# A change to a kernel

A Trainium2 kernel in Tile. Each change is traced through the code before it is run; then its result is given, and at the end why.

## The inputs

From the reference program:

~~~python
D_MODEL = 1024
BATCH = 1
SEQ = 1024
DEPTH = 2
DEC_BATCH = 8
DEC_SEQ = 4
PAST_LEN = 4096
PAGE_SIZE = 128
HEAD_DIM = 128
N_DIL_HEADS = 4
DIL_GROUPS = ((128, 1), (512, 4), (2048, 16))
N_GROUPS = len(DIL_GROUPS)
DIL_SPAN = 128
ATT_WIDTH = N_DIL_HEADS * HEAD_DIM
N_CROSS_HEADS = 4
CROSS_WIDTH = N_CROSS_HEADS * HEAD_DIM
N_MEM = 256
ROT_DIM = HEAD_DIM // 4
ROPE_THETA = 500000.0
S5_WIDTH = ATT_WIDTH
S5_GROUP = 16
S5_GROUPS = S5_WIDTH // S5_GROUP
S5_STATE = 64
D_FF = 2816
CONV_W = 3
BLOCK = 128
EPS = 1e-6
NEG = -1e30
N_A_LAYERS = (DEPTH + 1) // 2
N_B_LAYERS = DEPTH // 2
QKV_WIDTH = 3 * N_GROUPS * ATT_WIDTH
IN_A = QKV_WIDTH + CROSS_WIDTH
IN_B = S5_WIDTH + CROSS_WIDTH
MIX_OUT = ATT_WIDTH + CROSS_WIDTH
SCALE = HEAD_DIM ** -0.5
kernel_name = 'dilated_s5_hybrid_decode_step'
~~~

The reference program's inputs, by name, type and shape:

~~~text
x_prompt: float32 [1, 1024, 1024]
x_sample: float32 [8, 4, 1024]
cache_win0_kv: float32 [1, 8, 128, 2, 4, 128]
cache_win1_kv: float32 [1, 8, 512, 2, 4, 128]
cache_win2_kv: float32 [1, 8, 2048, 2, 4, 128]
cache_mem_kv: float32 [2, 8, 256, 2, 4, 128]
state_s5: float32 [1, 8, 2, 32, 64]
state_ffn_conv: float32 [2, 8, 2, 5632]
mem_prompt: float32 [1, 256, 1024]
g_mix: float32 [2, 1024]
g_ffn: float32 [2, 1024]
w_in_a: float32 [1, 1024, 5120]
g_q_dil: float32 [1, 3, 128]
g_k_dil: float32 [1, 3, 128]
w_in_b: float32 [1, 1024, 1024]
s5_lam_re: float32 [1, 32, 64]
s5_lam_im: float32 [1, 32, 64]
s5_log_dt: float32 [1, 32]
s5_b_re: float32 [1, 32, 64, 16]
s5_b_im: float32 [1, 32, 64, 16]
s5_c_re: float32 [1, 32, 16, 64]
s5_c_im: float32 [1, 32, 16, 64]
s5_d: float32 [1, 32, 16]
w_glu: float32 [1, 512, 512]
b_glu: float32 [1, 512]
g_mem: float32 [2, 1024]
w_mem_kv: float32 [2, 1024, 1024]
g_q_cross: float32 [2, 128]
g_k_cross: float32 [2, 128]
w_out: float32 [2, 1024, 1024]
w_up: float32 [2, 1024, 5632]
conv_w: float32 [2, 3, 5632]
conv_b: float32 [2, 5632]
w_down: float32 [2, 2816, 1024]
~~~

## The kernel

This version passes the check below. Parts that the changes do not touch are left out, as marked.

~~~python
import math
from collections import deque
from contextlib import ExitStack
import numpy as np
import concourse.bass as bass
import concourse.tile as tile
from concourse import mybir
F32 = mybir.dt.float32
F32R = mybir.dt.float32r
I32 = mybir.dt.int32
AF = mybir.ActivationFunctionType
ALU = mybir.AluOpType
AX = mybir.AxisListType
P = 128
# ... lines 15 to 52 left out
    same = (i[:, None] // 64) == (i[None, :] // 64)
# ... lines 54 to 94 left out
        self.dma, self.written, self.used, self.rings, self.held = {}, {}, {}, {}, set()
# ... lines 96 to 146 left out
                cost = 0.107 if turn else max(n * 4 / 2400 + 0.008, 0.107) + 0.03 if wide else max(n / 2400, 0.025) + 0.0025
            elif eng == "scalar":
                vecs = sum(hasattr(kw.get(x), "tensor") for x in ("scale", "bias", "accum_out"))
                cost = (0.051 if src.space == bass.MemoryType.PSUM else 0.094) + n * 0.833e-3 + 0.0935 * vecs
            elif eng == "gpsimd":
                cost = 0.147 + n * 2.105e-3
            else:
                k = max(n, src.free_size()) if op.startswith("reduce") else n
                vecs = any(hasattr(kw.get(x), "tensor") for x in ("scalar", "scalar1", "scalar2"))
                fast = op == "tensor_scalar" and all(a.space != bass.MemoryType.PSUM for a in ins + outs)
                cost = 0.065 + 0.065 * vecs + k * 1.04e-3 * (6 if op == "reciprocal" else 0.5 if fast else 1)
            end = self.t[eng] = start + cost
        for o in outs:
            lo, hi = self.span(o)
            w = self.written.setdefault(o.tensor.name, [])
            w[:] = [x for x in w if not (lo <= x[0] and x[1] <= hi)] + [(lo, hi, end, eng if op != "dma_start" else "dma")]
        for a in ins + outs:
            self.used[a.tensor.name] = max(self.used.get(a.tensor.name, 0.0), end)
class MeterEngine:
    OPS = ("matmul", "transpose", "dma_start", "activation", "copy", "square", "memset", "tensor_copy", "tensor_tensor",
           "tensor_scalar", "scalar_tensor_tensor", "tensor_tensor_scan", "tensor_tensor_reduce", "reduce_max", "reduce_sum", "reciprocal")
    def __init__(self, meter, name, engine):
        self.meter, self.name, self.engine = meter, name, engine
    def __getattr__(self, op):
        f = getattr(self.engine, op)
        if op not in self.OPS:
            return f
        def call(*args, **kw):
            self.meter.note(self.name, op, args, kw)
            return f(*args, **kw)
        return call
class Lane:
    def __init__(self):
        self.q, self.gate = deque(), ()
    def append(self, g):
        self.q.append(g)
    def __len__(self):
        return len(self.q)
    def step(self):
        try:
            g = next(self.q[0])
            self.gate = g if isinstance(g, tuple) else () if g is None else (g,)
        except StopIteration:
            self.q.popleft()
            self.gate = ()
    def has(self, what):
        return bool(self.gate) and self.gate[0] is what
    def side(self):
        return self.has(DVE) or self.has(ACT)
DVE, ACT, WAIT = "vector", "scalar", "wait"
class Kernel:
    def __init__(self, ctx, tc, I, O, dbg=None):
        self.m = Meter(tc.nc)
        self.tc, self.nc, self.I, self.O = tc, self.m, I, O
        self.cp = ctx.enter_context(tc.tile_pool(name="cp", bufs=1))
        self.sb = ctx.enter_context(tc.tile_pool(name="sb", bufs=1))
        self.dr = ctx.enter_context(tc.tile_pool(name="dr", bufs=1, space=bass.MemoryType.DRAM))
        self.psd = ctx.enter_context(tc.tile_pool(name="psd", bufs=PD, space=bass.MemoryType.PSUM))
        self.psm = ctx.enter_context(tc.tile_pool(name="psm", bufs=PM, space=bass.MemoryType.PSUM))
        self.uid = 0
        self.lanes = [Lane() for _ in range(14)]
        self.bulk = deque()
        self.bulk_at, self.bulk_on = 80.0, True
        self.xsp = [None] * 8
        self.wplan, self.wraw, self.wsp = [], {}, {}
        self.wi, self.wdeep, self.wlate = 0, 2, {}
        self.idle = False
    def _t(self, tag, shape, dt, bufs):
        self.uid += 1
        return self.sb.tile(list(shape), dt, tag=tag, name=f"{tag}{self.uid}", bufs=bufs)
    def A(self, shape=(P, 4, NT), dt=F32R):
        return self._t("A", shape, dt, 4)
# ... lines 219 to 231 stand in the diff
            t = self.psd.tile(list(shape), F32, tag="d", name=f"pd{self.uid}")
            self.m.bank("d", PD, t, hold)
        else:
            t = self.psm.tile(list(shape), F32, tag="m", name=f"pm{self.uid}")
            self.m.bank("m", PM, t, hold)
        return t
    def pd(self):
        while self.m.taken("d"):
            self.pump(True)
        self.uid += 1
        t = self.psd.tile([P, 512], F32, tag="d", name=f"pd{self.uid}")
        self.m.bank("d", PD, t)
        return t
    def c(self, name, lo=0, hi=None):
        o, w = COFF[name]
        return self.const[:, o + lo:o + (w if hi is None else hi)]
    def gate(self, lane):
        if lane.has(WAIT):
            return math.inf
        if lane.side():
            first = self.m.t[lane.gate[0]]
        else:
            first = self.m.bank_free("m", PM) if self.m.taken("m") < PM - 1 else math.inf
            if self.idle and self.m.taken("d") < PD - 1:
                first = min(first, self.m.bank_free("d", PD))
        return max(first, self.due(lane))
    def due(self, lane):
        return self.m.ready(lane.gate[lane.side():], lane.gate[0] if lane.side() else "tensor") if not lane.has(WAIT) else math.inf
    def pump(self, force=False):
        now, moved = self.m.t["tensor"] + 0.1, False
        self.wtick(now)
        for lane in sorted((x for x in self.lanes if len(x)), key=lambda x: (x is self.lanes[2], self.due(x))):
            if len(lane) and lane.has(WAIT):
                lane.step()
                moved |= not lane.has(WAIT)
            for _ in range(4):
                if not len(lane) or self.gate(lane) > now + 0.6 * (lane is self.lanes[2]):
                    break
                side = lane.side()
                lane.step()
                moved = True
                if not side:
                    break
        if force and not moved:
            lanes = [x for x in self.lanes if len(x)]
            if lanes:
                min(lanes, key=lambda x: (self.gate(x), x in self.lanes[0:3:2], self.due(x))).step()
        if self.bulk and self.bulk_on and now > self.bulk_at:
            self.bulk_at = now + 24.0
            o, i = self.bulk.popleft()
            self.nc.sync.dma_start(out=o, in_=i)
    def rest(self, n):
        for _ in range(n):
            yield
    def drain(self, *which):
        self.until(lambda: not any(len(self.lanes[i]) for i in (which or range(len(self.lanes)))))
    def until(self, done):
        self.idle = True
        while not done():
            self.pump(True)
        self.idle = False
    def wload(self, i):
        if i >= len(self.wplan) or i in self.wraw or i in self.wsp:
            return
        aps = self.wplan[i]
        if not isinstance(aps, list):
            aps = [aps]
        raw, k = self.B((P, sum(a.shape[1] for a in aps)) + tuple(aps[0].shape[2:])) if len(aps[0].shape) > 2 else self.B(aps[0].shape), 0
        for a in aps:
            self.nc.sync.dma_start(out=raw[:, k:k + a.shape[1]], in_=a)
            k += a.shape[1]
        self.wraw[i] = raw
    def whigh(self, i):
        raw = self.wraw.pop(i)
        hi, lo = self.B(raw.shape, F32R), self.B(raw.shape, F32R)
# ... lines 307 to 309 left out
    def wlow(self, i, eng=None):
        hi, lo = self.wsp[i]
        (eng or self.nc.vector).tensor_tensor(out=lo, in0=self.wlate.pop(i), in1=hi.bitcast(F32), op=ALU.subtract)
# ... lines 313 to 338 left out
        mm(ps, wh, ah, start=start, stop=False)
        mm(ps, wh, al, start=False, stop=False)
        mm(ps, wl, ah, start=False, stop=stop)
    def dense(self, kt, wat, aat, cgs=CG, along=False):
        if along:
            ps = [self.pd() for _ in cgs]
# ... lines 345 to 360 left out
        ps = self.dense(kt, lambda k: (hi[:, k, :], lo[:, k, :]), aat, cgs, along)
        self.pump()
        return ps
    def rstd_small(self, ssq, shape, inv_n, n=P):
        nc = self.nc
        v, t = (self.T(shape)[:n] for _ in range(2))
        b = self.T(shape, I32)[:n]
        r = self.T(shape)[:n]
        stt = nc.vector.scalar_tensor_tensor
# ... lines 370 to 372 left out
        for _ in range(3):
            nc.vector.tensor_tensor(out=t, in0=y, in1=y, op=ALU.mult)
            stt(out=t, in0=t, scalar=-0.5, in1=v, op0=ALU.mult, op1=ALU.mult)
            stt(out=r, in0=t, scalar=1.5, in1=y, op0=ALU.add, op1=ALU.mult)
# ... lines 377 to 380 left out
    def rowcast(self, ap1d, n=P):
        return ap1d.unsqueeze(0).to_broadcast([n, ap1d.shape[0]])
    def setup(self):
        nc, I = self.nc, self.I
# ... lines 385 to 389 left out
        nc, I = self.nc, self.I
# ... lines 391 to 396 left out
        ps = self.pm()
# ... lines 398 to 414 left out
    def mem_load(self):
        mt = [self.B((P, D)) for _ in range(2)]
# ... lines 417 to 419 left out
    def mem_prep(self, l, mt):
# ... lines 421 to 424 left out
        else:
            b = [self.B((P, 4, 256), F32R) for _ in range(4)]
            hl = self.memhl = lambda j, k: b[j * 2 + k // 4][:, k % 4, :]
        for k in range(8):
# ... lines 429 to 434 left out
            nc.vector.scalar_tensor_tensor(out=hl(1, k), in0=ps, scalar=self.g_mem(l, k), in1=hl(0, k).bitcast(F32), op0=ALU.mult, op1=ALU.subtract)
    def mem_norm(self, mt):
        nc = self.nc
        ss = self.T((P, 2))
# ... lines 439 to 446 left out
    def mem_kv(self, l):
        nc = self.nc
        hl = self.memhl
        kv = [self.B((P, D)) for _ in range(2)]
        kmt = self.B((P, 4, 256))
        out = self.O["p_mem"][l, 0].rearrange("m s h d -> m s (h d)")
        for hf in range(2):
            ps = [self.pd() for _ in range(2)]
# ... lines 455 to 472 left out
    def mem_keys(self, l, kv, kmt, out):
# ... lines 474 to 476 left out
        gk, ss = self.M(), self.T((P, 2, 4))
        nc.gpsimd.dma_start(out=gk, in_=self.rowcast(self.I["g_k_cross"][l]))
        for r in range(2):
            yield DVE, kv[r][:, :512]
            junk = self.M()
# ... lines 482 to 505 left out
    def start(self):
        nc, I = self.nc, self.I
# ... lines 508 to 517 left out
        self.xa = [self.L((P, 4, NT)) for _ in range(2)]
        self.x = [self.xa[k // 4][:, k % 4, :] for k in range(8)]
        self.xss = self.T((P, 9))
        nc.vector.memset(self.xss, 1.0)
        self.xsd, self.xsds = self.B(), 0
        for _ in gains:
# ... lines 524 to 545 left out
    def x_turn(self):
        nc = self.nc
        for _ in range(2):
# ... lines 549 to 580 left out
    def x_norm(self):
        nc = self.nc
        for g in range(3):
# ... lines 584 to 588 left out
            for j in range(3):
                dgs.append(self.M())
                nc.vector.tensor_scalar(out=dgs[j], in0=self.ident, scalar1=rs[:, j:j + 1], scalar2=None, op0=ALU.mult)
            yield tuple(dgs)
# ... lines 593 to 599 left out
    def x_scale(self):
        nc = self.nc
        hi, lo = self.h0
        for j in range(2):
            hi[j], lo[j] = self.A(), self.A()
            for g, (c0, n) in enumerate(CG):
# ... lines 606 to 608 left out
                for k in range(5):
# ... lines 610 to 616 left out
                    if prev is not None:
                        (nc.gpsimd if k < 4 else nc.vector).tensor_tensor(out=prev[0], in0=prev[1], in1=prev[2].bitcast(F32), op=ALU.subtract)
# ... lines 619 to 627 left out
    def split_to(self, src, hi, lo):
        self.nc.scalar.copy(out=hi, in_=src)
        self.nc.vector.tensor_tensor(out=lo, in0=src, in1=hi.bitcast(F32), op=ALU.subtract)
    def norm_dense(self, g, cgs, evac):
# ... lines 632 to 634 left out
        rs = self.T((P, 9))
# ... lines 636 to 640 left out
        def diag(i):
            for x, c, n in tokens(i):
                dgs[x] = self.M()
# ... lines 644 to 649 left out
        def scale(i):
            c0, n = CG[i]
            prev = None
            for k in range(9):
# ... lines 654 to 660 left out
                if prev is not None:
                    (nc.vector if k % 4 == 3 else nc.gpsimd).tensor_tensor(out=prev[0], in0=prev[1], in1=prev[2].bitcast(F32), op=ALU.subtract)
# ... lines 663 to 695 left out
        ws = [self.wnext(False, nc.gpsimd) for _ in range(2)]
        self.wdeep = 0
        for i in range(3):
# ... lines 699 to 706 left out
            ps = [self.pd() for _ in range(2)]
# ... lines 708 to 719 left out
    def spill_x(self, k):
        self.xsp[k] = self.dr.tile([P, NT], F32, name=f"xsp{self.uid}_{k}")
# ... lines 722 to 726 left out
    def residual(self, m, ps, last, spill=False):
# ... lines 728 to 748 left out
    def cross_evac(self, l, h, ps, q, qs, sqs):
        nc = self.nc
        sq = [self.S((P, 256)) for _ in range(4)]
# ... lines 752 to 763 left out
    def cross_scale(self, sq, a, done):
        nc = self.nc
        yield tuple(sq)
        ps = self.pm((P, 8, 64))
# ... lines 768 to 773 left out
    def cross_p(self, h, b0, q, a, done, kmt, kv, dst):
# ... lines 775 to 779 left out
        for st in range(b0, b0 + 5):
# ... lines 781 to 786 left out
            if st < b0 + 4:
                yield DVE, ps[:, :256]
                mx, nb, sm, rc = (self.T((P, 1)) for _ in range(4))
# ... lines 790 to 792 left out
            if st < b0 + 4:
                w = self.S((P, 256))
# ... lines 795 to 798 left out
            if st < b0 + 4:
# ... lines 800 to 807 left out
                t = self.S((P, 2, P))
# ... lines 809 to 813 left out
    def cross_s(self, l, qs, sqs, dst, ring_of, lane=None):
        nc = self.nc
        ps = self.pm((P, 8, 64))
# ... lines 817 to 819 left out
        a = self.T((P, 1))
        nc.vector.tensor_scalar(out=a, in0=rs, scalar1=SCALE, scalar2=None, op0=ALU.mult)
        yield ACT, a
        ssum, o = self.T((P, 8)), self.M()
# ... lines 824 to 830 left out
        def half(e):
            for s in range(2):
                fetch(e, s)
            for b in range(e, NB, ways):
# ... lines 835 to 852 left out
                mx, nb = self.T((P, 1)), self.T((P, 1))
# ... lines 854 to 857 left out
                w = self.S((P, 256))
# ... lines 859 to 865 left out
                t = self.S((P, 2, P))
# ... lines 867 to 887 left out
        st, rc = self.T((P, 1)), self.T((P, 1))
# ... lines 889 to 894 left out
        o2 = self.M()
# ... lines 896 to 902 left out
    def rope(self, x, nb, n, cos, sin):
        nc = self.nc
        xv = x[:, :, 0:32].rearrange("p b (h f) -> p b h f", h=2)
        t1, t2 = self.S((P, nb, 2, 16))[:n], self.S((P, nb, 2, 16))[:n]
        cb = cos.unsqueeze(2).to_broadcast([n, nb, 2, 16])
# ... lines 908 to 910 left out
        nc.vector.tensor_tensor(out=xv[:, :, 0, :], in0=t1[:, :, 0, :], in1=t2[:, :, 0, :], op=ALU.subtract)
        nc.vector.tensor_tensor(out=xv[:, :, 1, :], in0=t1[:, :, 1, :], in1=t2[:, :, 1, :], op=ALU.add)
    def group_consts(self):
        nc, I = self.nc, self.I
# ... lines 915 to 931 left out
    def attn(self, g, h, f, rt, gb):
# ... lines 933 to 939 left out
        def normed(ts, gain):
            ss = self.T((P, 2, 8))
            for s, t in enumerate(ts):
                for hf in range(2):
                    yield t[:, hf * 4:hf * 4 + 4, :]
                    for i in range(hf * 4, hf * 4 + 4):
                        nc.scalar.activation(out=self.M(), in_=t[:, i, :], func=AF.Square, accum_out=ss[:, s, i:i + 1])
# ... lines 947 to 984 left out
    def scores(self, g, h, part, qT, kT, vt):
# ... lines 986 to 990 left out
        for j in (part, part + 2):
            blocks = [(e, 2 * j + e, 0 if two(2 * j + e) else P) for e in range(2)]
            s, o = self.pm((P, 2, 256), True), self.S((P, 2, 130))
# ... lines 994 to 997 left out
            nb, w = self.T((P, 2)), [self.S((P, 256)) for _ in range(2)]
# ... lines 999 to 1006 left out
            yield tuple(w)
            p2, t = self.pm((P, 2, 2, P), True), [self.S((P, 2, P)) for _ in range(2)]
# ... lines 1009 to 1016 left out
            yield tuple(t)
# ... lines 1018 to 1061 left out
    def split(self, src, hi, lo):
# ... lines 1063 to 1066 left out
        eng.tensor_tensor(out=lo, in0=src, in1=hi.bitcast(F32), op=ALU.subtract)
    def combine(self, row, x01, x2):
        nc = self.nc
        xs = (x01[:, 0], x01[:, 1], x2)
        mx, den, rc = self.T((P, 4)), self.T((P, 4)), self.T((P, 4))
        f, fs = self.T((P, 3, 4)), self.T((P, 3, 4))
        tt = nc.vector.tensor_tensor
        tt(out=mx, in0=xs[0][:, :, 128], in1=xs[1][:, :, 128], op=ALU.max)
        tt(out=mx, in0=mx, in1=xs[2][:, :, 128], op=ALU.max)
        for g in range(3):
            tt(out=f[:, g, :], in0=xs[g][:, :, 128], in1=mx, op=ALU.subtract)
# ... lines 1078 to 1082 left out
        tt(out=den, in0=fs[:, 0, :], in1=fs[:, 1, :], op=ALU.add)
        tt(out=den, in0=den, in1=fs[:, 2, :], op=ALU.add)
        nc.vector.reciprocal(out=rc, in_=den)
        tt(out=f, in0=f, in1=rc.unsqueeze(1).to_broadcast([P, 3, 4]), op=ALU.mult)
        yield DVE
        for g in range(3):
            x = xs[g][:, :, 0:P]
            nc.gpsimd.tensor_tensor(out=x, in0=x, in1=f[:, g, :].unsqueeze(2).to_broadcast([P, 4, P]), op=ALU.mult)
# ... lines 1091 to 1095 left out
        ps = self.pm((P, 4, P), True)
# ... lines 1097 to 1101 left out
    def swa_init(self):
# ... lines 1103 to 1109 left out
        self.sw_m, self.sw_s = self.T((P, 16)), self.T((P, 16))
        self.nring, self.sw_ready, self.sw_done = 0, 0, 0
    def swa_prep(self, g, h, sm, gb):
        nc, I = self.nc, self.I
# ... lines 1114 to 1117 left out
        ps = self.pm((P, 4, P))
        st, sv = self.S((NSM, 2, P)), self.M((NSM, P))
# ... lines 1120 to 1123 left out
        ro = self.T((NSM, 2, 16))
        nc.gpsimd.dma_start(out=ro, in_=I["rope_s"].rearrange("p (a f) -> p a f", a=2))
        yield DVE, st, ro
        ss = self.T((P, 2))[:NSM]
        for s in range(2):
            self.sumsq(ss[:, s:s + 1], st[:, s, :], self.M()[:NSM])
# ... lines 1130 to 1133 left out
        self.rope(st, 2, NSM, ro[:, 0].unsqueeze(1).to_broadcast([NSM, 2, 16]), ro[:, 1].unsqueeze(1).to_broadcast([NSM, 2, 16]))
# ... lines 1135 to 1139 left out
        for s, t in enumerate(self.reps[self.sw_ready % 2]):
            nc.gpsimd.dma_start(out=t.rearrange("p a d -> p (a d)"),
                                in_=sc[s].rearrange("(b t) d -> b (t d)", t=4).unsqueeze(1).to_broadcast([NB, 16, 512]))
# ... lines 1143 to 1145 left out
    def swa(self, g, h):
        nc, I = self.nc, self.I
# ... lines 1148 to 1171 left out
        mk, sco = self.T((P, 48)), self.T((P, 12, 4))
# ... lines 1173 to 1189 left out
        for idx, (s, ci) in enumerate(order):
# ... lines 1191 to 1194 left out
            if s == 1 and ci == 0:
                sf = sco[:, :J]
                nc.vector.tensor_tensor(out=sf, in0=sf, in1=mk[:, :J * 4].rearrange("p (j t) -> p j t", t=4), op=ALU.add)
                mg, sg = self.T((P, 4)), self.T((P, 4))
                mo, so = self.sw_m[:, x0:x1], self.sw_s[:, x0:x1]
                nc.vector.reduce_max(out=mg, in_=sf.rearrange("p j t -> p t j"), axis=AX.X)
                if g > 0:
                    al = self.T((P, 4))
                    nc.vector.tensor_tensor(out=mg, in0=mo, in1=mg, op=ALU.max)
                    nc.vector.tensor_tensor(out=al, in0=mo, in1=mg, op=ALU.subtract)
                    nc.scalar.activation(out=al, in_=al, func=AF.Exp, scale=SCALE)
                nc.vector.tensor_copy(out=mo, in_=mg)
                nc.vector.tensor_tensor(out=sf, in0=sf, in1=mg.unsqueeze(1).to_broadcast([P, J, 4]), op=ALU.subtract)
# ... lines 1208 to 1215 left out
            for pi, (sl, j, t, new) in enumerate(pairs(ci)):
                x = ((ks, vs)[s] if new else cur)[:, sl, :]
                if s == 0:
                    nc.vector.tensor_tensor_reduce(out=self.M(), in0=x, in1=q[:, t, :], scale=1.0, scalar=0.0,
# ... lines 1220 to 1227 left out
    def swa_final(self, j, dst):
# ... lines 1229 to 1232 left out
        ps = self.pm((P, 4, P))
        self.nc.tensor.transpose(ps[:8, 0, :], self.sw_m[:, j * 8:j * 8 + 8], self.ident)
        self.nc.tensor.transpose(ps[:8, 1, :], self.sw_s[:, j * 8:j * 8 + 8], self.ident)
        mt, stt = self.M((8, P)), self.M((8, P))
        nc.scalar.copy(out=mt, in_=ps[:8, 0, :])
        nc.scalar.copy(out=stt, in_=ps[:8, 1, :])
        yield DVE, mt, stt
        mx, den, rc = (self.T((8, 8)) for _ in range(3))
        mv = mt.rearrange("x (b q) -> x b q", q=16)
        sv = stt.rearrange("x (b q) -> x b q", q=16)
        nc.vector.reduce_max(out=mx, in_=mv, axis=AX.X)
        nc.vector.tensor_tensor(out=mv, in0=mv, in1=mx.unsqueeze(2).to_broadcast([8, 8, 16]), op=ALU.subtract)
        yield ACT, mt
        nc.scalar.activation(out=mt, in_=mt, func=AF.Exp, scale=SCALE)
        yield DVE, mt
        nc.vector.tensor_tensor(out=sv, in0=mv, in1=sv, op=ALU.mult)
        nc.vector.reduce_sum(out=den, in_=sv, axis=AX.X)
        nc.vector.reciprocal(out=rc, in_=den)
        nc.vector.tensor_tensor(out=mv, in0=mv, in1=rc.unsqueeze(2).to_broadcast([8, 8, 16]), op=ALU.mult)
        yield mt
        ps = self.pm()
        self.nc.tensor.transpose(ps[:, :8], mt, self.ident[:8, :8])
        wn = self.T((P, 8))
        nc.vector.tensor_copy(out=wn, in_=ps[:, :8])
        yield DVE, wn
        for x in range(8):
            nc.vector.tensor_scalar(out=ov[:, x, :], in0=ov[:, x, :], scalar1=wn[:, x:x + 1], scalar2=None, op0=ALU.mult)
        yield ov
        ps = self.pm((P, 8, 64))
        for x in range(8):
            nc.tensor.matmul(ps[:, x, :], ov[:, x, :], self.c("bones"), start=True, stop=True)
        for a in range(2):
            hs, ls = (dst[:, e, a, NPR:].rearrange("p (b t) -> p t b", t=4) for e in range(2))
            src = ps[:, a * 4:a * 4 + 4, 0:8]
            nc.scalar.copy(out=hs, in_=src)
            nc.vector.tensor_tensor(out=ls, in0=src, in1=hs.bitcast(F32), op=ALU.subtract)
        if j:
            self.ov = self.ring = self.reps = self.sw_m = self.sw_s = None
        self.sw_split = j + 1
    def exp_exact(self, out, x, z):
        nc = self.nc
        ts, stt = nc.vector.tensor_scalar, nc.vector.scalar_tensor_tensor
        xc, n, r, p = z(), z(), z(), z()
        ts(out=xc, in0=x, scalar1=-87.0, scalar2=88.0, op0=ALU.max, op1=ALU.min)
        ts(out=n, in0=xc, scalar1=1.0 / math.log(2.0), scalar2=12582912.0, op0=ALU.mult, op1=ALU.add)
        ts(out=n, in0=n, scalar1=-12582912.0, scalar2=None, op0=ALU.add)
        stt(out=r, in0=n, scalar=-0.693359375, in1=xc, op0=ALU.mult, op1=ALU.add)
        stt(out=r, in0=n, scalar=2.12194440e-4, in1=r, op0=ALU.mult, op1=ALU.add)
        ts(out=p, in0=r, scalar1=1.0 / 40320, scalar2=None, op0=ALU.mult)
        for f in (5040, 720, 120, 24, 6, 2, 1):
            stt(out=p, in0=p, scalar=1.0 / f, in1=r, op0=ALU.add, op1=ALU.mult)
        b = self.T((P, 16), I32)
        ts(out=b, in0=n, scalar1=127.0, scalar2=8388608.0, op0=ALU.add, op1=ALU.mult)
        stt(out=out, in0=p, scalar=1.0, in1=b.bitcast(F32), op0=ALU.add, op1=ALU.mult)
    def sin_of(self, out, th, turn, z):
        nc = self.nc
        ts, stt = nc.vector.tensor_scalar, nc.vector.scalar_tensor_tensor
        n, m, r = z(), z(), z()
        ts(out=n, in0=th, scalar1=1.0 / (2 * math.pi), scalar2=turn, op0=ALU.mult, op1=ALU.add)
        ts(out=n, in0=n, scalar1=12582912.0, scalar2=None, op0=ALU.add)
        ts(out=n, in0=n, scalar1=-12582912.0, scalar2=None, op0=ALU.add)
        c1, c2 = 6.28125, 0.0019350051879882812
        c3 = 2 * math.pi - c1 - c2
        stt(out=r, in0=n, scalar=-c1, in1=th, op0=ALU.mult, op1=ALU.add)
        stt(out=r, in0=n, scalar=-c2, in1=r, op0=ALU.mult, op1=ALU.add)
        stt(out=r, in0=n, scalar=-c3, in1=r, op0=ALU.mult, op1=ALU.add)
        ts(out=r, in0=r, scalar1=2 * math.pi * turn, scalar2=None, op0=ALU.add)
        ts(out=r, in0=r, scalar1=-3.1415925, scalar2=3.1415925, op0=ALU.max, op1=ALU.min)
        nc.scalar.activation(out=out, in_=r, func=AF.Sin)
    def s5_phases(self, mag, co, si):
        nc = self.nc
        tt = nc.vector.tensor_tensor
# ... lines 1305 to 1311 stand in the diff
            tt(out=u, in0=r, in1=r, op=ALU.mult)
            tt(out=v, in0=i, in1=i, op=ALU.mult)
            tt(out=u, in0=u, in1=v, op=ALU.add)
            nc.vector.tensor_scalar(out=u, in0=u, scalar1=-0.5, scalar2=1.5, op0=ALU.mult, op1=ALU.add)
            tt(out=r, in0=r, in1=u, op=ALU.mult)
            tt(out=i, in0=i, in1=u, op=ALU.mult)
        def times(ro, io, r, i, r1, i1, n):
            r1, i1 = (t.unsqueeze(2).to_broadcast([P, 16, n]) for t in (r1, i1))
            u, v = s1[:, :, :n], s2[:, :, :n]
            tt(out=u, in0=r, in1=r1, op=ALU.mult)
            tt(out=v, in0=i, in1=i1, op=ALU.mult)
            tt(out=u, in0=u, in1=v, op=ALU.subtract)
            tt(out=v, in0=r, in1=i1, op=ALU.mult)
            tt(out=f[:, :, :n], in0=i, in1=r1, op=ALU.mult)
            tt(out=io, in0=v, in1=f[:, :, :n], op=ALU.add)
            nc.vector.tensor_copy(out=ro, in_=u)
            unit(ro, io, n)
        br, bi = b
        for w, r in ((co, br), (si, bi)):
            nc.vector.tensor_copy(out=r[:, :, 1], in_=w)
        x = br[:, :, 1:2], bi[:, :, 1:2]
        unit(*x, 1)
# ... lines 1334 to 1340 stand in the diff
                nc.vector.tensor_copy(out=r[:, :, 1], in_=br[:, :, 16])
                nc.vector.tensor_copy(out=i[:, :, 1], in_=bi[:, :, 16])
            n = 1
            while n < top:
                times(r[:, :, n + 1:2 * n + 1], i[:, :, n + 1:2 * n + 1], r[:, :, 1:n + 1], i[:, :, 1:n + 1], r[:, :, n], i[:, :, n], n)
                n *= 2
# ... lines 1347 to 1353 stand in the diff
            tt(out=o[:, 1], in0=ar, in1=xi, op=ALU.mult)
            tt(out=t[:, 1], in0=ai, in1=xr, op=ALU.mult)
            yield DVE
            tt(out=o[:, 0], in0=o[:, 0], in1=t[:, 0], op=ALU.subtract)
            tt(out=o[:, 1], in0=o[:, 1], in1=t[:, 1], op=ALU.add)
            nc.sync.dma_start(out=self.d_rot[:, i], in_=o.rearrange("p r a b -> p r (a b)"))
            yield DVE
    def s5_prep(self):
        nc, I = self.nc, self.I
        tt, ts, stt = nc.vector.tensor_tensor, nc.vector.tensor_scalar, nc.vector.scalar_tensor_tensor
        self.d_win = self.dr.tile([P, 16, 2, P], F32, name="d_win")
        self.d_rot = self.dr.tile([P, 16, 2, P], F32, name="d_rot")
        self.d_cl = self.dr.tile([P, 16, 2, P], F32, name="d_cl")
        self.d_t = self.dr.tile([P, 32, P], F32, name="d_t")
        d_ks = self.dr.tile([16, 32, P], F32, name="d_ks")
        zt = [self.S((P, 16, 16)) for _ in range(2)]
        zi = [0]
        def z():
            zi[0] += 1
            return zt[(zi[0] - 1) // 16][:, (zi[0] - 1) % 16, :]
        rows = self.S((16, 2, P))
        nc.gpsimd.dma_start(out=rows[:, 0, :], in_=I["s5_lam_re"][0].rearrange("(i e) p -> i (e p)", e=2))
        nc.gpsimd.dma_start(out=rows[:, 1, :], in_=I["s5_lam_im"][0].rearrange("(i e) p -> i (e p)", e=2))
        ldt, drow, ldr = self.T((16, 2)), self.T((32, 16)), self.M((16, P))
        nc.gpsimd.dma_start(out=ldt, in_=I["s5_log_dt"][0].rearrange("(i e) -> i e", e=2))
        nc.gpsimd.dma_start(out=drow, in_=I["s5_d"][0])
        bre, bim = self.S((P, 16, 16)), self.S((P, 16, 16))
        nc.gpsimd.dma_start(out=bre, in_=I["s5_b_re"][0].rearrange("(i e) p c -> (e p) i c", e=2))
        nc.gpsimd.dma_start(out=bim, in_=I["s5_b_im"][0].rearrange("(i e) p c -> (e p) i c", e=2))
        cn = [self.S((P, 2, P)) for _ in range(2)]
        for ri, nm in enumerate(("s5_c_re", "s5_c_im")):
            v = I[nm][0].rearrange("(f i e) c p -> f e i c p", f=2, e=2)
            for f in range(2):
                for e in range(2):
                    nc.gpsimd.dma_start(out=cn[ri][:, f, e * 64:(e + 1) * 64], in_=v[f, e])
        zero = self.M()
        nc.gpsimd.memset(zero, 0.0)
        nc.gpsimd.dma_start(out=self.d_t, in_=zero.unsqueeze(1).to_broadcast([P, 32, P]))
        yield DVE, ldt
        nc.vector.tensor_copy(out=ldr.rearrange("i (e p) -> i e p", e=2), in_=ldt.unsqueeze(2).to_broadcast([16, 2, 64]))
        yield (rows, ldr, drow, *cn)
        ps = self.pm()
        for j in range(3):
            self.nc.tensor.transpose(ps[:, j * 16:(j + 1) * 16], rows[:, j, :] if j < 2 else ldr, self.ident[:16, :16])
        self.nc.tensor.transpose(ps[:16, 64:96], drow, self.ident[:32, :32])
        dT = self.T((16, 32))
        nc.vector.tensor_copy(out=dT, in_=ps[:16, 64:96])
        ar, ai, ld = z(), z(), z()
        for j, t in enumerate((ar, ai, ld)):
            nc.vector.tensor_copy(out=t, in_=ps[:, j * 16:(j + 1) * 16])
        pc = self.pm((P, 4, P))
        for j in range(4):
            self.nc.tensor.transpose(pc[:, j, :], cn[j // 2][:, j % 2, :], self.ident)
        cre, cim = self.S((P, 16, 16)), self.S((P, 16, 16))
        nc.scalar.copy(out=cre.rearrange("p i c -> p (i c)"), in_=pc[:, 0:2, :].rearrange("p a b -> p (a b)"))
        nc.scalar.copy(out=cim.rearrange("p i c -> p (i c)"), in_=pc[:, 2:4, :].rearrange("p a b -> p (a b)"))
        yield
        dt, xr, th, mag, co, si = (z() for _ in range(6))
        self.exp_exact(dt, ld, z)
        yield DVE
        tt(out=xr, in0=ar, in1=dt, op=ALU.mult)
        tt(out=th, in0=ai, in1=dt, op=ALU.mult)
        self.exp_exact(mag, xr, z)
        yield DVE
        self.sin_of(si, th, 0.0, z)
        self.sin_of(co, th, 0.25, z)
        yield DVE, co
        yield from self.s5_phases(mag, co, si)
        pwr, pwi = self.S((P, 16, 9)), self.S((P, 16, 9))
        nc.vector.memset(pwr[:, :, 0], 1.0)
        nc.vector.memset(pwi[:, :, 0], 0.0)
        lr, li = pwr[:, :, 1], pwi[:, :, 1]
        tt(out=lr, in0=mag, in1=co, op=ALU.mult)
        tt(out=li, in0=mag, in1=si, op=ALU.mult)
        t1, t2, den, fr, fi, x1 = (z() for _ in range(6))
        tt(out=t1, in0=ar, in1=ar, op=ALU.mult)
        tt(out=t2, in0=ai, in1=ai, op=ALU.mult)
        tt(out=den, in0=t1, in1=t2, op=ALU.add)
        nc.vector.reciprocal(out=den, in_=den)
        ts(out=x1, in0=lr, scalar1=-1.0, scalar2=None, op0=ALU.add)
        tt(out=t1, in0=x1, in1=ar, op=ALU.mult)
        tt(out=t2, in0=li, in1=ai, op=ALU.mult)
        tt(out=t1, in0=t1, in1=t2, op=ALU.add)
        tt(out=fr, in0=t1, in1=den, op=ALU.mult)
        tt(out=t1, in0=li, in1=ar, op=ALU.mult)
        tt(out=t2, in0=x1, in1=ai, op=ALU.mult)
        tt(out=t1, in0=t1, in1=t2, op=ALU.subtract)
        tt(out=fi, in0=t1, in1=den, op=ALU.mult)
        yield DVE
        a, b = z(), z()
        for k in range(2, 9):
            h = k // 2
            g = k - h
            tt(out=a, in0=pwr[:, :, h], in1=pwr[:, :, g], op=ALU.mult)
            tt(out=b, in0=pwi[:, :, h], in1=pwi[:, :, g], op=ALU.mult)
            tt(out=pwr[:, :, k], in0=a, in1=b, op=ALU.subtract)
            tt(out=a, in0=pwr[:, :, h], in1=pwi[:, :, g], op=ALU.mult)
            tt(out=b, in0=pwi[:, :, h], in1=pwr[:, :, g], op=ALU.mult)
            tt(out=pwi[:, :, k], in0=a, in1=b, op=ALU.add)
            yield DVE
        lm = self.lmat
        nc.vector.tensor_copy(out=lm[:, 0, 0, :], in_=pwr[:, :, 4])
        nc.vector.tensor_copy(out=lm[:, 1, 1, :], in_=pwr[:, :, 4])
        nc.vector.tensor_copy(out=lm[:, 1, 0, :], in_=pwi[:, :, 4])
        ts(out=lm[:, 0, 1, :], in0=pwi[:, :, 4], scalar1=-1.0, scalar2=None, op0=ALU.mult)
        bbr, bbi, t3 = (self.S((P, 16, 16)) for _ in range(3))
        frb, fib = (f.unsqueeze(2).to_broadcast([P, 16, 16]) for f in (fr, fi))
        tt(out=bbr, in0=bre, in1=frb, op=ALU.mult)
        tt(out=t3, in0=bim, in1=fib, op=ALU.mult)
        tt(out=bbr, in0=bbr, in1=t3, op=ALU.subtract)
        tt(out=bbi, in0=bim, in1=frb, op=ALU.mult)
        tt(out=t3, in0=bre, in1=fib, op=ALU.mult)
        tt(out=bbi, in0=bbi, in1=t3, op=ALU.add)
        yield DVE
        dd = [self.S((16, 16, 16)) for _ in range(2)]
        for hf in range(2):
            tt(out=dd[hf], in0=self.ident[:16, :16].unsqueeze(1).to_broadcast([16, 16, 16]),
               in1=dT[:, hf * 16:(hf + 1) * 16].unsqueeze(2).to_broadcast([16, 16, 16]), op=ALU.mult)
        prv = [self.S((P, 16, 8)) for _ in range(2)]
        for tau in range(8):
            nc.vector.tensor_copy(out=prv[0][:, :, tau], in_=pwr[:, :, 7 - tau])
            nc.vector.tensor_copy(out=prv[1][:, :, tau], in_=pwi[:, :, 7 - tau])
        yield DVE
        for q in range(8):
            cl = []
# ... lines 1479 to 1503 stand in the diff
                tt(out=ks[:, :, 0:16], in0=ks[:, :, 0:16], in1=dv, op=ALU.add)
                nc.gpsimd.dma_start(out=d_ks.rearrange("c (i e) x -> c e i x", e=2)[:, e, q * 2:q * 2 + 2, :], in_=ks)
                yield
        for q in range(8):
            nc.gpsimd.dma_start(out=self.d_t[q * 16:(q + 1) * 16, :, q * 16:], in_=d_ks[:, :, 0:P - q * 16])
        yield
        for i in range(16):
            yield DVE
            br_, bi_ = (c[:, i].unsqueeze(1).to_broadcast([P, 8, 16]) for c in (bbr, bbi))
            pr_, pi_ = (c[:, i].unsqueeze(2).to_broadcast([P, 8, 16]) for c in prv)
            t, o = self.S((P, 8, 16)), self.S((P, 2, 8, 16))
            tt(out=o[:, 0], in0=br_, in1=pr_, op=ALU.mult)
            tt(out=t, in0=bi_, in1=pi_, op=ALU.mult)
            tt(out=o[:, 0], in0=o[:, 0], in1=t, op=ALU.subtract)
            yield DVE
            tt(out=t, in0=br_, in1=pi_, op=ALU.mult)
            tt(out=o[:, 1], in0=bi_, in1=pr_, op=ALU.mult)
            tt(out=o[:, 1], in0=o[:, 1], in1=t, op=ALU.add)
            yield o
            ps = self.pm((P, 4, P))
            for ri in range(2):
                self.nc.tensor.transpose(ps[:, ri, :], o[:, ri].rearrange("p t c -> p (t c)"), self.ident)
            w = self.S((P, 2, P))
            nc.scalar.copy(out=w, in_=ps[:, 0:2, :])
            nc.gpsimd.dma_start(out=self.d_win[:, i], in_=w)
            yield
    def s5_init(self):
        nc, I = self.nc, self.I
        self.s5u, self.s5b = self.L((P, 32, 144)), self.L((P, 2, 16, 145))
        self.s5r = self.S((P, 2, 16, 8))
        bt = self.s5b
        nc.gpsimd.memset(bt[:, :, :, 8:17], 0.0)
        for hf in range(2):
            r = self.B((16, D))
            nc.sync.dma_start(out=r, in_=I["state_s5"][0].rearrange("b r g p -> (b r) (g p)")[:, hf * D:(hf + 1) * D])
            yield r
            ps = self.pm((P, 32, 16))
            for i in range(8):
                self.nc.tensor.transpose(ps[:, i, :], r[:, i * P:(i + 1) * P], self.ident[:16, :16])
            nc.vector.tensor_copy(out=bt[:, :, hf * 8:hf * 8 + 8, 0:8], in_=ps[:, 0:8, :].rearrange("p i (b r) -> p r i b", r=2))
    def s5_u_evac(self, m, i, ps):
        nc = self.nc
        if i == 0:
            self.up[m] = self.B((P, 8, P)), self.M((P, 8, 16))
            nc.gpsimd.memset(self.up[m][1], 0.0)
        up, us = self.up[m]
        c0, n = CG[i]
        n = min(n, NPR - c0)
        src = ps[:, :n].rearrange("p (c t) -> p c t", t=8)
        dst = up[:, :, c0 // 8:(c0 + n) // 8].rearrange("p t c -> p c t")
        if i == 1:
            nc.vector.tensor_copy(out=dst, in_=src)
        else:
            nc.scalar.copy(out=dst, in_=src)
        if i < 2:
            return
        self.up[m] = None
        src = ps[:, 320:352].rearrange("p (b t) -> p b t", t=4)
        nc.vector.tensor_copy(out=us[:, 0:4, 0:8].rearrange("p t b -> p b t"), in_=src)
        nc.vector.tensor_copy(out=us[:, 4:8, 8:16].rearrange("p t b -> p b t"), in_=src)
        nc.sync.dma_start(out=self.d_u[m * P:(m + 1) * P, :, 16:144], in_=up)
        nc.sync.dma_start(out=self.d_u[m * P:(m + 1) * P, :, 0:16], in_=us)
        uv = self.d_u.rearrange("(g c) t x -> t c g x", c=16)
        win, rot = self.B((P, 4, 2, P)), self.B((P, 4, 2, P))
        nc.sync.dma_start(out=win, in_=self.d_win[:, m * 4:m * 4 + 4])
        nc.sync.dma_start(out=rot, in_=self.d_rot[:, m * 4:m * 4 + 4])
        for tau in range(8):
            nc.sync.dma_start(out=self.s5u[tau * 16:(tau + 1) * 16, m * 8:m * 8 + 8], in_=uv[tau][:, m * 8:m * 8 + 8])
        self.lanes[0].append(self.s5_states(m, win, rot))
    def s5_states(self, m, win, rot):
        nc = self.nc
        tt = nc.vector.tensor_tensor
        u, bt = self.s5u, self.s5b
        i0, i1 = m * 4, m * 4 + 4
        tl, cl = self.B((P, 8, P)), self.B((P, 4, 2, P))
        nc.sync.dma_start(out=tl, in_=self.d_t[:, m * 8:m * 8 + 8])
        nc.sync.dma_start(out=cl, in_=self.d_cl[:, i0:i1])
        yield u[:, m * 8:m * 8 + 8], win
        for i in range(i0, i1):
            ps = self.pm((P, 2, 256))
            for e in range(2):
                for ri in range(2):
                    nc.tensor.matmul(ps[e * 64:(e + 1) * 64, ri, :136], win[:, i - i0, ri, e * 64:(e + 1) * 64], u[:, 2 * i + e, 8:144], start=True, stop=True)
# ... lines 1587 to 1591 left out
        wr, wi = (rot[:, :, j, :].unsqueeze(1).to_broadcast([P, 2, 4, P]) for j in range(2))
        t = self.B((P, 2, 4, P))
        for back in range(2):
# ... lines 1595 to 1598 left out
            tt(out=x[:, 0], in0=x[:, 0], in1=t[:, 1], op=ALU.subtract if back else ALU.add)
            tt(out=x[:, 1], in0=x[:, 1], in1=t[:, 0], op=ALU.add if back else ALU.subtract)
            yield DVE
            if not back:
                for ri in range(2):
                    for i in range(i0, i1):
                        y = bt[:, ri, i, 17:145]
                        nc.vector.tensor_tensor_scan(out=y, data0=self.rho[:, i:i + 1].to_broadcast([P, P]), data1=y, initial=0.0, op0=ALU.mult, op1=ALU.add)
        del t, rot, x, wr, wi
        self.lanes[2].append(self.s5_out(m, tl, cl))
    def s5_out(self, m, tl, cl):
# ... lines 1610 to 1612 left out
        yield bt[:, 1, m * 4:m * 4 + 4, 17:145], tl, cl
        ye = y.rearrange("p (i e) x -> p e i x", e=2)
        for j in range(0, 4, 2):
            ps = [self.pm((P, 2, 256)) for _ in range(2)]
            for w in range(2):
                for e in range(2):
                    nc.tensor.matmul(ps[e][:, w, :144], tl[:, (j + w) * 2 + e, :], ye[:, e, j + w, :], start=True, stop=False)
                for ri in range(2):
                    for e in range(2):
                        sl = slice(e * 64, e * 64 + 64)
                        nc.tensor.matmul(ps[e][:, w, :144], cl[sl, j + w, ri, :], bt[sl, ri, m * 4 + j + w, 0:144], start=False, stop=ri == 1)
# ... lines 1624 to 1631 left out
    def s5_final(self):
        nc = self.nc
        tt = nc.vector.tensor_tensor
# ... lines 1635 to 1637 left out
        sf = self.S((P, 16, 8, 2))
        sfv = sf.rearrange("p i b r -> p r i b")
        for o in range(2):
            yield DVE
            t = self.S((P, 2, 16, 8))
            tt(out=t, in0=bt[:, :, :, 0:8], in1=self.lmat[:, o].unsqueeze(3).to_broadcast([P, 2, 16, 8]), op=ALU.mult)
            tt(out=sfv[:, o], in0=t[:, 0], in1=t[:, 1], op=ALU.add)
            tt(out=sfv[:, o], in0=sfv[:, o], in1=sr[:, o], op=ALU.add)
        fin = self.T((P, 32))
# ... lines 1647 to 1650 left out
        ps = self.pm((P, 4, P))
        self.nc.tensor.transpose(ps[:32, 0, :], fin, self.ident)
        po = self.M((32, P))
# ... lines 1654 to 1678 left out
    def glu(self):
# ... lines 1680 to 1683 left out
        for m in range(4):
# ... lines 1685 to 1690 left out
            for lo, hi, t in ((0, NPR, 8), (NPR, NT, 4)):
# ... lines 1692 to 1695 left out
                nc.vector.scalar_tensor_tensor(out=ls, in0=src, scalar=0.5, in1=hs.bitcast(F32), op0=ALU.mult, op1=ALU.subtract)
# ... lines 1697 to 1725 left out
    def conv(self, ct, i, ps, out):
        nc = self.nc
        w = [self.cw[:, j, ct:ct + 1] for j in range(4)]
        stt = nc.vector.scalar_tensor_tensor
        ident = AF.Identity
        if i == 0:
            nc.scalar.activation(out=out[:, 0:352], in_=ps[:, 0:352], func=ident, scale=w[2], bias=w[3])
            stt(out=out[:, 1:352], in0=ps[:, 0:351], scalar=w[1], in1=out[:, 1:352], op0=ALU.mult, op1=ALU.add)
            stt(out=out[:, 2:352], in0=ps[:, 0:350], scalar=w[0], in1=out[:, 2:352], op0=ALU.mult, op1=ALU.add)
# ... lines 1735 to 1738 left out
        stt(out=o, in0=ps[:, 1:1 + n], scalar=w[1], in1=o, op0=ALU.mult, op1=ALU.add)
        stt(out=o, in0=ps[:, 0:n], scalar=w[0], in1=o, op0=ALU.mult, op1=ALU.add)
        if i == 1:
            return
        ext = self.T((P, 8, 6))
# ... lines 1744 to 1751 left out
        stt(out=o, in0=ext[:, :, 1:5], scalar=w[1], in1=o, op0=ALU.mult, op1=ALU.add)
        stt(out=o, in0=ext[:, :, 0:4], scalar=w[0], in1=o, op0=ALU.mult, op1=ALU.add)
    def conv_load(self, l):
        nc, I = self.nc, self.I
        rows = [self.S((44, 2, P)) for _ in range(2)]
# ... lines 1757 to 1759 left out
        self.cw, self.cst = self.S((P, 4, 44)), self.B((P, 44, 18))
# ... lines 1761 to 1767 left out
        yield tuple(rows)
        ps = self.pm()
# ... lines 1770 to 1801 left out
    def gated(self, a, b, hi, lo):
# ... lines 1803 to 1809 left out
        nc.vector.tensor_tensor(out=lo, in0=a, in1=hi.bitcast(F32), op=ALU.subtract)
    def ffn(self, l, *side):
# ... lines 1812 to 1820 left out
        def down(c, late=iter(())):
            ws = [self.wnext(False) for _ in range(2)]
# ... lines 1823 to 1835 left out
        for c in range(NHT // 2):
            hid[c] = self.L((P, 2, 2, NT), F32R)
            for j in range(2):
# ... lines 1839 to 1849 left out
                if c == 0 or j == 0:
                    for _ in late:
# ... lines 1852 to 1873 left out
        I, W = self.I, self.wplan
# ... lines 1875 to 1916 left out
        I, O = self.I, self.O
# ... lines 1918 to 1924 left out
    def run(self):
# ... lines 1926 to 1931 left out
        self.og = [[self.dr.tile([NPR, 130], F32, name=f"og{g}_{h}") for h in range(4)] for g in range(3)]
        self.xm = [self.dr.tile([P, NPR], F32, name=f"xm{h}") for h in range(4)]
        self.scr = [[self.dr.tile([3, NSM, P], F32, name=f"scr{g}_{h}") for h in range(4)] for g in range(3)]
        xo = [[self.dr.tile([P, NT], F32, name=f"xo{l}_{h}") for h in range(4)] for l in range(2)]
# ... lines 1936 to 1946 left out
        qs, sqs = self.M((P, 4, NSM)), self.M((P, 4, NSM))
        self.scored, self.crossed, self.mix, self.mixed, self.sw_split, self.gathered = [0] * 4, 0, [], 0, 0, 0
        for n in range(12):
            hd, g = n // 3, n % 3
            self.until(lambda: all(len(x) <= n for x, n in zip(self.lanes, (1, 2, 3, 1))))
            for x in CROSS_AT.get(n, ()):
                ps = self.dense_w(8, h)
                q, a, done = self.B((P, NPR)), self.T((P, 8)), []
# ... lines 1955 to 1959 left out
            if n == 2:
                del kmt, kv
                self.lanes[9].append(self.combine_head(0))
                self.lanes[4].append(self.cross_s(0, qs, sqs, xo[0], lambda: [[self.B((P, 2, 512)) for _ in range(2)]]))
# ... lines 1964 to 1971 left out
            f, sm = [], self.M((P, 3, NSM))
# ... lines 1973 to 2021 left out
        qs, sqs = self.M((P, 4, NSM)), self.M((P, 4, NSM))
        cq = []
        for hd in range(4):
# ... lines 2025 to 2028 left out
            q, a, done = self.B((P, NPR)), self.T((P, 8)), []
# ... lines 2030 to 2062 left out
def kernel(**inputs):
# ... lines 2064 to 2069 left out
    for name, a in src.items():
        arrays[f"in_{name}"] = a
        ins[name] = nc.dram_tensor(f"in_{name}", a.shape, mybir.dt.from_np(a.dtype), kind="ExternalInput").ap()
    for name, shape in _OUTS:
        outs[name] = nc.dram_tensor(f"out_{name}", shape, F32, kind="ExternalOutput").ap()
# ... lines 2075 to 2077 left out
    return tuple(r.results[0][f"out_{n}"] for n, _ in _OUTS)
~~~

## The check

Each version is built for the chip and then run in the instruction-level simulator with its race detector on. The run must end, and the outputs must be finite and agree with the reference within bounds. A version can fail by a data race, a semaphore race, a deadlock, NaN or inf, wrong values, a read of memory that it has not written, or a refusal by the build. The simulator fills memory that was never written with NaN and refuses most reads of bytes that still belong to an earlier tile. Tile gives a tile its slot at its first write; tiles of one tag take their slots in the order in which the code first writes them, while other ready work may be reordered; a deadlock over slots is found when the kernel is built.

## Change 1, to the kernel above

~~~diff
--- before.py
+++ after.py
@@ -219,13 +219,13 @@
     def L(self, shape, dt=F32):
         return self._t("L", shape, dt, 2)
     def B(self, shape=(P, NT), dt=F32):
-        return self._t("B", shape, dt, 19)
-    def S(self, shape=(P, 288), dt=F32):
-        return self._t("S", shape, dt, 15)
+        return self._t("B", shape, dt, 20)
+    def S(self, shape=(P, 256), dt=F32):
+        return self._t("S", shape, dt, 14)
     def M(self, shape=(P, 128), dt=F32):
-        return self._t("M", shape, dt, 5)
+        return self._t("M", shape, dt, 4)
     def T(self, shape, dt=F32):
-        return self._t("T", shape, dt, 18)
+        return self._t("T", shape, dt, 15)
     def pm(self, shape=(P, 512), hold=False):
         self.uid += 1
         if self.idle and self.m.bank_free("d", PD) < self.m.bank_free("m", PM):
@@ -1305,7 +1305,7 @@
         nc.vector.tensor_copy(out=self.rho, in_=mag)
         for _ in range(3):
             tt(out=self.rho, in0=self.rho, in1=self.rho, op=ALU.mult)
-        a, b = self.S((P, 16, 2, 9)), [self.S((P, 16, 17)) for _ in range(2)]
+        a, b = ([self.S((P, 16, n)) for _ in range(2)] for n in (9, 17))
         f, s1, s2 = self.S((P, 16, 8)), self.S((P, 16, 8)), self.S((P, 16, 8))
         def unit(r, i, n):
             u, v = f[:, :, :n], s1[:, :, :n]
@@ -1334,7 +1334,7 @@
         for _ in range(3):
             times(*x, *x, br[:, :, 1], bi[:, :, 1], 1)
             yield DVE
-        for r, i, top in ((br, bi, 16), (a[:, :, 0, :], a[:, :, 1, :], 8)):
+        for r, i, top in ((br, bi, 16), (*a, 8)):
             nc.vector.memset(r[:, :, 0], 1.0)
             nc.vector.memset(i[:, :, 0], 0.0)
             if top == 8:
@@ -1347,7 +1347,7 @@
                 yield DVE
         for i in range(16):
             o, t = self.S((P, 2, 8, 16)), self.S((P, 2, 8, 16))
-            ar, ai = (a[:, i, j, 0:8].unsqueeze(2).to_broadcast([P, 8, 16]) for j in range(2))
+            ar, ai = (a[j][:, i, 0:8].unsqueeze(2).to_broadcast([P, 8, 16]) for j in range(2))
             xr, xi = (b[j][:, i, 0:16].unsqueeze(1).to_broadcast([P, 8, 16]) for j in range(2))
             tt(out=o[:, 0], in0=ar, in1=xr, op=ALU.mult)
             tt(out=t[:, 0], in0=ai, in1=xi, op=ALU.mult)
@@ -1479,25 +1479,26 @@
             for i in (2 * q, 2 * q + 1):
                 cr_, ci_ = (c[:, i].unsqueeze(1).to_broadcast([P, 9, 16]) for c in (cre, cim))
                 pr_, pi_ = (c[:, i].unsqueeze(2).to_broadcast([P, 9, 16]) for c in (pwr, pwi))
-                t, o = self.S((P, 9, 16)), self.S((P, 2, 9, 16))
-                tt(out=o[:, 0], in0=cr_, in1=pr_, op=ALU.mult)
+                t, o = self.S((P, 9, 16)), [self.S((P, 9, 16)) for _ in range(2)]
+                tt(out=o[0], in0=cr_, in1=pr_, op=ALU.mult)
                 tt(out=t, in0=ci_, in1=pi_, op=ALU.mult)
-                tt(out=o[:, 0], in0=o[:, 0], in1=t, op=ALU.subtract)
+                tt(out=o[0], in0=o[0], in1=t, op=ALU.subtract)
                 yield DVE
                 tt(out=t, in0=cr_, in1=pi_, op=ALU.mult)
-                tt(out=o[:, 1], in0=ci_, in1=pr_, op=ALU.mult)
-                stt(out=o[:, 1], in0=o[:, 1], scalar=-1.0, in1=t, op0=ALU.mult, op1=ALU.subtract)
-                nc.gpsimd.dma_start(out=self.d_cl[:, i], in_=o.rearrange("p r k c -> p r (k c)")[:, :, 16:])
+                tt(out=o[1], in0=ci_, in1=pr_, op=ALU.mult)
+                stt(out=o[1], in0=o[1], scalar=-1.0, in1=t, op0=ALU.mult, op1=ALU.subtract)
+                for ri in range(2):
+                    nc.gpsimd.dma_start(out=self.d_cl[:, i, ri], in_=o[ri][:, 1:, :].rearrange("p k c -> p (k c)"))
                 cl.append(o)
                 yield DVE
-            yield tuple(cl)
+            yield tuple(t for o in cl for t in o)
             for e in range(2):
                 ps = self.pm((P, 4, P))
                 sl = slice(e * 64, e * 64 + 64)
                 for w in range(2):
                     i = q * 2 + w
                     for ri, bb in enumerate((bbr, bbi)):
-                        nc.tensor.matmul(ps[:16, w, :], bb[sl, i, :], cl[w][sl, ri, 0:8, :], start=ri == 0, stop=ri == 1)
+                        nc.tensor.matmul(ps[:16, w, :], bb[sl, i, :], cl[w][ri][sl, 0:8, :], start=ri == 0, stop=ri == 1)
                 ks = self.S((16, 2, P))
                 nc.scalar.copy(out=ks, in_=ps[:16, 0:2, :])
                 dv = dd[q // 4].rearrange("c (i e) x -> c e i x", e=2)[:, e, (q % 4) * 2:(q % 4) * 2 + 2, :]
~~~

### Trace

1. The hunks in order.
- Pool tags: B 19 to 20 slots, S 15 to 14 with default width 256, M 5 to 4, T 18 to 15.
- `s5_phases`: the single S tile `a` of (P, 16, 2, 9) becomes two S tiles of (P, 16, 9). `b` stays two tiles of (P, 16, 17).
- The power loop takes `*a`. The rotation loop reads `a[j][:, i, 0:8]`.
- `s5_prep`, q loop: `o` of (P, 2, 9, 16) becomes a list of two S tiles of (P, 9, 16). The write to `d_cl` becomes two DMAs. The yielded tuple is flattened, and the matmul reads `cl[w][ri][sl, 0:8, :]`.

2. Shapes of S. The old maximum was 288 elements, 1152 bytes. The largest printed S tile is now 16 x 17 = 272 elements, 1088 bytes, since slots of one tag take the largest tile. `self.S((P, 2, 130))` is 260 elements and fits. S goes from 17280 to 15232 bytes. M gives back 512 bytes. B adds one slot, 1056 x 4 = 4224 bytes if NT is 1056. The growth is below 1 KiB before T's saving, and the whole pool total cannot be formed because `COFF` and some constants are not shown. The question of space stays without a finding.

3. Indices of the phases. `a, b = ([...] for n in (9, 17))` unpacks a generator of two lists, so `a` has width 9 and `b` width 17. In the power loop, the entry (a[0], a[1], 8) writes columns 0 and 1, then n = 1 writes column 2, n = 2 writes 3:5 and n = 4 writes 5:9. Column 8 is the last and exists. The rotation loop at i = 0, 7 and 15 reads `a[j][:, i, 0:8]`, [P, 8], broadcast to [P, 8, 16]. All eight columns are written. The values match the old ones.

4. Indices of the q loop. `o[ri][:, 1:, :]` is 8 x 16 = 128 elements from element 16 on, the same elements as the old `[:, :, 16:]`. It goes to `d_cl[:, i, ri]`, also [P, 128]. For q = 0 i is 0 and 1, for q = 7 it is 14 and 15. The matmul operand is the partition half `sl` by 8 x 16, and `bb[sl, i, :]` starts at the same partition 0 or 64. Output `ps[:16, w, :]` is 128 columns in one bank. All operands stay fp32 in SBUF. Legality closes.

5. Does the generator expression disturb `t`? `tuple(t for o in cl for t in o)` has its own scope. The first yielded element is a tile, not `DVE`, so `Lane.has(DVE)` is false and the gate acts as a tensor gate, as intended.

6. S slots in `s5_phases`. Live at the calls of `times`: `zt` 2, `bre`, `bim` 2, `cre`, `cim` 2, then `a` 2, `b` 2, and `f`, `s1`, `s2` 3. That is 13 against 14 slots; `rows` and `cn` had their last read in the transposes. It was 12 against 15. In the rotation loop `f`, `s1`, `s2` are finished, so 10 plus `o`, `t` is 12. This lane alone fits, with one slot spare.

7. S slots before the q loop. `pwr`, `pwi` are read for every i in the loop. `cre`, `cim` likewise. `bbr`, `bbi` feed the matmuls and the later i loop. `dd` is two tiles, `dd[0]` read for q = 0 to 3 and `dd[1]` for q = 4 to 7. `prv` is two tiles, written before the q loop and read only in the following `for i in range(16)`. `zt`, `bre`, `bim` end with `bbr`, `bbi`. So 10 S tiles are held on entry.

8. First trip, q = 0, i = 0. `o[0]`, `t`, `o[1]` are first written: 13 live. `t` ends at `stt(out=o[1], ...)`. `cl.append(o)` keeps two tiles for the matmuls: 12 live.

9. q = 0, i = 1. `tt(out=o[0], ...)` takes slot 13, `tt(out=t, ...)` slot 14. The new `t` is written again by `tt(out=t, in0=cr_, in1=pi_, ...)` and read by the last `stt`. Between them stands the first write of `o[1]`, which is the fifteenth tile. There are 14 slots. In the old code `o[:, 1]` lay in the tile of `o[:, 0]`, so the same point had 10 + 1 + 1 + 1 = 13 of 15.

10. Which of the 14 could be freed before that write? `prv` needs the later loop, whose `t` and `o` are S tiles first written after this one. `dd[0]` is read into `ks`, a later S tile. `dd[1]`, `pwr`, `pwi`, `cre`, `cim` are needed at later trips with later S tiles. `bbr`, `bbi` are needed for later matmuls. `t` and `o[0]` of i = 1 wait on this trip.

11. Only the two tiles of `cl[0]` remain. Their last readers are the w = 0 matmuls for e = 0 and e = 1, written in the code after the blocked `o[1]`. In the code's order this closes a cycle: `o[1]` waits for a slot, and the slot waits for matmuls behind `o[1]`. Those matmuls do not read `cl[1]`, so a scheduler that moves ready work could issue both early and free a slot. For e = 1 this also needs a second `pm` bank free and a move past e = 0's w = 1 matmul. The escape is possible but narrow.

12. At q = 4 to 7 `dd[0]` is finished and the peak is 14, exactly the limit, with nothing left for another lane. The trips q = 1 to 3 repeat 15, and the two `ks` tiles of the previous trip must also have finished their DMAs. Any S tile that another lane holds at a yield, such as `w` of `scores` kept over `yield tuple(w)` or `t` over `yield tuple(t)`, adds to 15. Which lanes run beside `s5_prep` is in left-out lines.

13. M at 4 slots. `qs` and `sqs` are held from before the first head until `cross_s`, queued at n == 2. `sm` is one more, and `swa_prep` holds `sv` while `self.M()[:NSM]` takes a scratch tile: `qs`, `sqs`, `sv` and scratch are 4. `mem_keys` holds `gk` over yields with a `junk` beside it. If such lanes overlap, the count reaches 5 or more, where 5 slots existed before. `s5_prep` itself holds `ldr` over a yield. The exact overlap is in left-out lines.

14. T at 15. `rstd_small` takes four, `combine` five, `swa` about six with `mk`, `sco`, `mg`, `sg`, `al`. The total across lanes cannot be formed from the printed lines. It adds risk in the same direction.

15. Weighing. The values, indices and operands of the rewritten lines hold. The slot count does not: splitting `o` raises the need in the q loop to 15 S tiles in code order while the tag drops to 14, and M and T shrink as well. The forecast is a slot cycle that the build reports, with early w = 0 matmuls as the one escape seen.

Verdict before the run: it deadlocks (chance of passing: 24 in 100).

### Result

The version deadlocked.

~~~text
DeadlockException: Deadlock detected!
Tile S2963_14527 (needed by I-14531, InstTensorTensor from kernel.py::176) is waiting for a slot of tag 'S' of pool 'sb' (bufs=14); all of that tag's slots are held by S2634_11872, S2773_12733, S2774_12734, S2906_14064, S2907_14065, S2936_14358, S2937_14359, S2947_14437, S2948_14438, S2949_14441, S2950_14442, S2956_14488, S2957_14489, S2964_14528.
If the tiles on a line above must be live at the same time, raise bufs= for their tag or give some of them another tag.
  line 2076, in kernel: with tile.TileContext(nc) as tc, ExitStack() as ctx, tc.manual_schedule():
~~~

## Trying a fix

Step 9 found this cycle, one tile late. S2963 is the second `t`; S2964 is its `o[0]`, S2956 and S2957 are `cl[0]`. Ten more are step 7's set. S2634, likely `self.cw`, is the uncounted one. The split needs 16; a repair must take early `prv` and `dd` out.

~~~diff
--- before.py
+++ after.py
@@ -1420,5 +1420,5 @@
         yield DVE, co
         yield from self.s5_phases(mag, co, si)
-        pwr, pwi = self.S((P, 16, 9)), self.S((P, 16, 9))
+        pwr, pwi = self.S((P, 16, 11)), self.S((P, 16, 9))
         nc.vector.memset(pwr[:, :, 0], 1.0)
         nc.vector.memset(pwi[:, :, 0], 0.0)
@@ -1466,12 +1466,5 @@
         tt(out=bbi, in0=bbi, in1=t3, op=ALU.add)
         yield DVE
-        dd = [self.S((16, 16, 16)) for _ in range(2)]
-        for hf in range(2):
-            tt(out=dd[hf], in0=self.ident[:16, :16].unsqueeze(1).to_broadcast([16, 16, 16]),
-               in1=dT[:, hf * 16:(hf + 1) * 16].unsqueeze(2).to_broadcast([16, 16, 16]), op=ALU.mult)
-        prv = [self.S((P, 16, 8)) for _ in range(2)]
-        for tau in range(8):
-            nc.vector.tensor_copy(out=prv[0][:, :, tau], in_=pwr[:, :, 7 - tau])
-            nc.vector.tensor_copy(out=prv[1][:, :, tau], in_=pwi[:, :, 7 - tau])
+        nc.vector.tensor_copy(out=pwr[:16, :, 9:11], in_=dT.rearrange("c (i e) -> c i e", e=2))
         yield DVE
         for q in range(8):
@@ -1479,5 +1472,5 @@
             for i in (2 * q, 2 * q + 1):
                 cr_, ci_ = (c[:, i].unsqueeze(1).to_broadcast([P, 9, 16]) for c in (cre, cim))
-                pr_, pi_ = (c[:, i].unsqueeze(2).to_broadcast([P, 9, 16]) for c in (pwr, pwi))
+                pr_, pi_ = (c[:, i, 0:9].unsqueeze(2).to_broadcast([P, 9, 16]) for c in (pwr, pwi))
                 t, o = self.S((P, 9, 16)), [self.S((P, 9, 16)) for _ in range(2)]
                 tt(out=o[0], in0=cr_, in1=pr_, op=ALU.mult)
@@ -1502,6 +1495,6 @@
                 ks = self.S((16, 2, P))
                 nc.scalar.copy(out=ks, in_=ps[:16, 0:2, :])
-                dv = dd[q // 4].rearrange("c (i e) x -> c e i x", e=2)[:, e, (q % 4) * 2:(q % 4) * 2 + 2, :]
-                tt(out=ks[:, :, 0:16], in0=ks[:, :, 0:16], in1=dv, op=ALU.add)
+                for w in range(2):
+                    stt(out=ks[:, w, 0:16], in0=self.ident[:16, :16], scalar=pwr[:16, q * 2 + w, 9 + e:10 + e], in1=ks[:, w, 0:16], op0=ALU.mult, op1=ALU.add)
                 nc.gpsimd.dma_start(out=d_ks.rearrange("c (i e) x -> c e i x", e=2)[:, e, q * 2:q * 2 + 2, :], in_=ks)
                 yield
@@ -1509,4 +1502,8 @@
             nc.gpsimd.dma_start(out=self.d_t[q * 16:(q + 1) * 16, :, q * 16:], in_=d_ks[:, :, 0:P - q * 16])
         yield
+        prv = [self.S((P, 16, 8)) for _ in range(2)]
+        for tau in range(8):
+            nc.vector.tensor_copy(out=prv[0][:, :, tau], in_=pwr[:, :, 7 - tau])
+            nc.vector.tensor_copy(out=prv[1][:, :, tau], in_=pwi[:, :, 7 - tau])
         for i in range(16):
             yield DVE
~~~

The q loop now enters with six tiles of its own plus S2634, so `cl[0]`, `t` and both new `o` tiles reach 12 of 14. `pwr` grows to 176 elements, below 272, and carries `dT` in columns 9 and 10; group 4q + 2w + e matches the old `dd` index. Space does not grow. The main risk is a second slot cycle in S, M or T among lanes whose lines are left out, since all three tags shrank. Chance of passing: 57 in 100.

The patched version passed the check.

The run confirms that the build finds slots for the whole kernel and that outputs agree; no chip ran it. The patch cures the fault, keeping the split and the smaller tags. It computes `prv` after the q loop, and it adds the diagonal term with one `stt` for each `w` in place of one addition from `dd`. Moving `prv` and dropping `dd` were not tested apart. "must take early `prv` and `dd` out" is too strong: `prv` alone gives 14 of 14 by count. `self.cw` was a guess at left-out lines.

## Why change 1 failed

Tiles of one tag that are live together need that many slots; the message says so itself. `cl[0]` ends only at matmuls written after the second `t` and `o`, and the build did not issue them ahead of the blocked write of `t`. For e = 1 the w = 0 matmuls also stand behind the w = 1 matmuls of e = 0, which read the second `o`. Before the change `o` was one tile, and this point peaked at 11 + 1 + 1 + 1 = 14 of 15.

On a chip. The build stops while the instructions are being ordered, so no program exists and nothing reaches a chip.

The trace in hindsight. Steps 7 to 11 decided it: splitting `o` while S falls to 14 leaves `cl[0]` held for later matmuls. The block came one write earlier than step 9 put it, at `t`, because a tile from outside step 7's count held a slot. The totals of steps 7 to 9 and 12 count one lane alone and are one too low for the tag: 11 tiles were held on entry, the second `o[1]` would be the sixteenth, and the old code had 14 of 15 there. Step 12 allowed for such a tile without naming it; `self.cw` is a printed candidate.

Step 2 is false: "The growth is below 1 KiB before T's saving". With its own figures, 4224 - 2048 - 512 = 1664 bytes.

Step 11's "possible but narrow" escape did not happen. Steps 13 and 14 rested on left-out lines. The patched version keeps M at 4 and T at 15, so neither is a fault in this check. Space at B = 20 holds there too.

To carry over. When a change splits a tile, lengthens a tile's life or takes slots from a tag, count the live tiles of that tag at each first write, each until its last reader, and include long-lived tiles set up by other generators.
